# A change to a kernel

A Trainium2 kernel in Tile. Each change is traced through the code before it is run; then its result is given, and at the end why.

## The inputs

From the reference program:

~~~python
D_MODEL = 1024
BATCH = 1
SEQ = 256
DEPTH = 2
GRID_W = 64
CTX_LEN = 256
EPS = 1e-6
F32 = jnp.float32
D_MIX = D_MODEL
N_MIXERS = 4
D_GROUP = D_MIX // N_MIXERS
HY_ORDER = 2
HY_HEADS = 4
HY_SHORT = 3
HY_EMB = 33
HY_BANDS = (HY_EMB - 1) // 2
HY_FFN = 64
HY_TARGET = 1e-2
HY_FAST_PCT = 0.3
HY_SLOW_PCT = 1.5
GM_CHUNK = 128
GM_HEADS = 4
CV_WIDTH = 31
CV_GROUPS = 4
MLA_HEADS = 4
MLA_NOPE = 64
MLA_ROPE = 32
MLA_V = 64
MLA_Q_RANK = 192
MLA_KV_RANK = 128
ROPE_BASE = 10000.0
ATTN_BLOCK = 128
N_EXPERTS = 16
N_EXPERT_GROUPS = 4
EXPERTS_PER_GROUP = N_EXPERTS // N_EXPERT_GROUPS
TOP_K = 2
GROUP_SCORE_TOPK = 2
D_EXPERT = 512
HY_COLS = (HY_ORDER + 1) * D_GROUP
GM_COLS = 2 * D_GROUP
CV_COLS = 2 * D_GROUP
MQ_COLS = MLA_Q_RANK
MKV_COLS = MLA_KV_RANK + MLA_ROPE
HY_OFF = 0
GM_OFF = HY_OFF + HY_COLS
CV_OFF = GM_OFF + GM_COLS
MQ_OFF = CV_OFF + CV_COLS
MKV_OFF = MQ_OFF + MQ_COLS
IN_COLS = MKV_OFF + MKV_COLS
kernel_name = "hybrid_hymba_flow_block"
~~~

The reference program's inputs, by name, type and shape:

~~~text
x: float32 [1, 256, 1024]
c: float32 [1, 1024]
ctx: float32 [1, 256, 1024]
c_ctx: float32 [1024]
ada_w: float32 [2, 1024, 6144]
ada_b: float32 [2, 6144]
norm1_g: float32 [2, 1024]
norm2_g: float32 [2, 1024]
w_in: float32 [2, 1024, 2144]
hy_short_w: float32 [2, 3, 768]
hy_short_b: float32 [2, 768]
hy_f_w1: float32 [2, 33, 64]
hy_f_b1: float32 [2, 64]
hy_f_freq: float32 [2, 64]
hy_f_w2: float32 [2, 64, 64]
hy_f_b2: float32 [2, 64]
hy_f_w3: float32 [2, 64, 1024]
hy_bias: float32 [2, 2, 256]
gm_ln_g: float32 [2, 256]
gm_ln_b: float32 [2, 256]
gm_ws: float32 [2, 4, 128, 128]
gm_bs: float32 [2, 4, 128]
cv_dw_w: float32 [2, 31, 256]
cv_dw_b: float32 [2, 256]
cv_ln_g: float32 [2, 256]
cv_ln_b: float32 [2, 256]
mla_qa_norm: float32 [2, 192]
w_uq: float32 [2, 192, 384]
mla_kva_norm: float32 [2, 128]
w_ukv: float32 [2, 128, 512]
mix_norm_g: float32 [2, 1024]
w_out: float32 [2, 1024, 1024]
w_router: float32 [1024, 16]
router_bias: float32 [16]
exp_w_gate: float32 [2, 16, 1024, 512]
exp_w_up: float32 [2, 16, 1024, 512]
exp_w_down: float32 [2, 16, 512, 1024]
final_norm_g: float32 [1024]
~~~

## The kernel

This version passes the check below. Parts that the changes do not touch are left out, as marked.

~~~python
import math
from contextlib import ExitStack
import numpy as np
import concourse.bass as bass
import concourse.tile as tile
from concourse import mybir
from concourse._compat import with_exitstack
F32 = mybir.dt.float32
F32R = mybir.dt.float32r
I32 = mybir.dt.int32
AF = mybir.ActivationFunctionType
OP = mybir.AluOpType
AX = mybir.AxisListType
ET = mybir.EngineType
PSUM = bass.MemoryType.PSUM
DRAM = bass.MemoryType.DRAM
D = 1024
L = 256
NE = 16
EPS = 1e-6
CH = 2048
RING = 2
ARING = 3
WIDE, MOST = (3, 5), (1, 99)
BANKS = {"tp": 1, "md": 1, "pj": 2, "sc": 2, "ob": 2}
ORDER = (0, 1, 6, 7, 4, 5, 2, 3)
MANUAL = {ET.PE}
SLOTS = (24, 24)
# ... lines 29 to 35 stand in the diff
MAGIC = 12582912.0
PI_IN = 3.1415925
T_CONST, T_CONST2 = 9.0, 17.0
T_X = (14.3, 15.8, 22.0, 23.5)
T_ADA = (7.5, 13.0, 20.5, 26.0, 29.0, 32.0, 38.0, 41.0)
def _offsets(parts):
    at, out = 0, {}
    for name, n in parts:
        out[name] = (at, n)
        at += n
    return out, at
CONST, NCONST = _offsets([
    ("ident", 128), ("ones", 128), ("sel", 2), ("df", 1024),
    ("di", 1024), ("cosq", 256), ("sinq", 256), ("ktab", 512), ("upper", 128), ("gblk", 128), ("rep", 128),
    ("iota", 128), ("iota2", 256), ("slot", 3), ("spare", 1), ("tid", 4), ("stk", 16), ("wg", 4), ("low", 16), ("gsel", 2),
])
NFIRST, NLATE = CONST["df"][0], CONST["di"][0]
FCONST, NFCONST = _offsets([("kx0", 256), ("ki0", 256), ("dec", 512)])
PAR, NPAR = _offsets([
    ("hsw", 18), ("hsb", 6), ("hyb", 4), ("cvw", 62), ("cvb", 2), ("cvg", 2), ("cvl", 2),
# ... lines 56 to 63 left out
TURNS = [4 * (p % 4) + 3 - p // 4 for p in range(NE)]
class Loom:
    def __init__(self):
        self.t, self.tasks, self.events, self.spent = 0.0, [], {}, 0.0
    def add(self, gen, rank):
        self.tasks.append([rank, len(self.tasks), gen, self.t, None])
    def fire(self, name, delay=0.0):
        self.events[name] = self.t + self.spent + delay
    def run(self, until=None):
        while self.tasks and until not in self.events:
            best, soonest = None, None
            for task in self.tasks:
                at = task[3]
                if task[4] is not None:
# ... lines 78 to 80 left out
                if soonest is None or at < soonest:
                    soonest = at
                if at <= self.t + 1e-9 and (best is None or task[:2] < best[:2]):
                    best = task
            if best is None:
                assert soonest is not None, [(x[0], x[4]) for x in self.tasks]
# ... lines 87 to 100 left out
def hybrid_block_kernel(ctx: ExitStack, tc: tile.TileContext, xin, const, fconst, par, fpar, misc, fng,
                        ada, win, wout, exps, out, dump=None, upto=99):
    nc = tc.nc
    P = 128
    kc = ctx.enter_context(tc.tile_pool(name="kc", bufs=1))
    ring = ctx.enter_context(tc.tile_pool(name="ring", bufs=1))
    psp = ctx.enter_context(tc.tile_pool(name="psp", bufs=1, space=PSUM))
    drp = ctx.enter_context(tc.tile_pool(name="drp", bufs=1, space=DRAM))
    def right(name, bufs=1):
        return tc.tile_pool(name=name, bufs=bufs, side="right")
    def bank(tag="tp"):
        return psp.tile([P, 512], F32, name="b_" + tag, tag=tag, bufs=BANKS[tag])
    class Ring:
        def __init__(self, pool, size, tag=None):
            self.pool, self.size, self.tag, self.users, self.tiles = pool, size, tag, [], []
        def next(self, n, again):
            self.users.append(n)
            i = (len(self.users) - 1) % self.size
            if self.tag is None:
                return self.pool[i]
            if again and len(self.tiles) >= self.size:
                self.tiles.append(self.tiles[-self.size])
            else:
                self.tiles.append(self.pool.tile([P, CH], F32, name="w", tag=self.tag, bufs=self.size))
            return self.tiles[-1]
    class Stream:
# ... lines 127 to 132 left out
        def pump(self, most=1 << 30):
            while self.emitted < len(self.plan) and most:
# ... lines 135 to 137 left out
                for n, r in enumerate(self.rings if kind == "exp" else self.rings[:1]):
                    old = r.users[-r.size] if len(r.users) >= r.size else -1
                    turn = TURNS.index(a // 6) if kind == "exp" and not l else 0
                    if old in self.released and not (n == 0 and turn == NE - 1):
                        free.append((-1 if n == 0 else old, n))
# ... lines 143 to 146 left out
                self.loads.append((w[:, :ap.shape[1]], ap))
# ... lines 148 to 150 left out
        def take(self, *spec):
            assert self.plan[self.taken] == spec, (self.plan[self.taken], spec)
            self.taken += 1
            return self.held.pop(self.taken - 1)
# ... lines 155 to 175 left out
    for l in range(2):
        main.plan += [("win", l, q) for q in range(9)] + [("wout", l, q) for q in range(4)]
        main.plan += [("exp", l, 6 * e + q) for e in TURNS for q in range(6)]
    loom = Loom()
    def mm(out_, lhsT, rhs, **kw):
# ... lines 181 to 184 left out
        tiles = (4 if cols <= 32 else 2 if cols <= 64 else 1) if "tile_position" in kw else 1
# ... lines 186 to 190 left out
    def transpose(out_, in_, idn):
        loom.spent += 0.215
        nc.tensor.transpose(out_, in_, idn)
    def open_wide(l, size):
        pool = ctx_wide.enter_context(tc.tile_pool(name=f"wide{l}", bufs=size))
        main.rings.append(Ring(pool, size, "w"))
        if l:
            main.rings.append(Ring(ring, ARING, "m"))
# ... lines 199 to 207 left out
    def C(name, a=0, b=None):
        at, n = CONST[name]
        return cst[:, at + a:at + (n if b is None else b)]
    def MS(name, a=0, b=None):
        at, n = MISC[name]
        return msc[:, at + a:at + (n if b is None else b)]
    ident = C("ident")
    ones = C("ones")
# ... lines 216 to 219 left out
    def inv_sqrt(pool, src, n, tag):
        r = tag if pool is None else pool.tile([P] + list(src.shape[1:]), F32, name=tag)
# ... lines 222 to 226 left out
    def copy(dst, src):
        rr["n"] += 1
        if rr["n"] % 2:
            nc.scalar.activation(dst, src, AF.Copy)
        else:
            nc.vector.tensor_copy(dst, src)
    rowp = ctx.enter_context(tc.tile_pool(name="rowp", bufs=2))
    rp = ctx.enter_context(tc.tile_pool(name="rp", bufs=1))
    def mod_cols(l, a, tag="md"):
# ... lines 236 to 238 left out
        for k in range(8):
            g = k % 4
            mm(b[32 * g:32 * g + 32, :L], lhsT=sT[:, k, :], rhs=w[:, k * L:(k + 1) * L],
               start=(k < 4), stop=(k >= 4), tile_position=(0, 32 * g))
# ... lines 243 to 246 left out
        else:
            nc.scalar.activation(r, b[:, :L], AF.Copy)
        yield 1.2
        b = bank(tag)
        for q in range(2):
            mm(b[:, 2 * q:2 * q + 2], lhsT=r[:, q * P:(q + 1) * P], rhs=C("sel"), start=True, stop=True)
# ... lines 253 to 266 left out
    def bcast(v, h, c):
        b = bank("ob")
        for q in range(4):
            nc.tensor.matmul(b[:, q * P:(q + 1) * P], lhsT=v[:, 4 * h + q, c:c + 1].to_broadcast([P, P]), rhs=ident,
                             start=True, stop=True)
        return b
    hbuf = drp.tile([512, D], F32, name="hbuf")
    kbuf = drp.tile([P, 5, 512], F32, name="kbuf")
    sums = drp.tile([1280, 512], F32, name="sums")
    xres, norms = {}, []
    fcs = {}
    def spectra(l, slot, KS):
# ... lines 279 to 300 left out
        ks = [slot("ks").rearrange("p (o c) -> p o c", o=2) for _ in range(2)]
        kd = [slot("kd").rearrange("p (o c) -> p o c", o=2) for _ in range(2)]
        ka = []
        for o in range(2):
            for tt in range(2):
                b = bank("sc")
# ... lines 307 to 315 left out
                ka.append(a)
                nc.vector.tensor_tensor(ks[tt][:, o], k[:, 0], k[:, 1], op=OP.add)
                nc.gpsimd.tensor_tensor(kd[tt][:, o], k[:, 0], k[:, 1], op=OP.subtract)
# ... lines 319 to 322 left out
        nb = bank("sc")
# ... lines 324 to 330 left out
        b = bank("sc")
        for j in range(4):
            mm(b[:, j * P:(j + 1) * P], lhsT=rn4[:, j:j + 1].to_broadcast([P, P]), rhs=ident, start=True, stop=True)
        rn = slot("rn")
        nc.scalar.activation(rn, b, AF.Copy)
        yield 0.8
        def spectrum(i, mat, src):
            b = bank("sc")
# ... lines 339 to 343 left out
        for m in range(2):
            spectrum(m, lambda tt: C("df", tt * 512 + m * P, tt * 512 + (m + 1) * P), ks)
# ... lines 346 to 355 left out
    def mix(l):
        T = 4 if l == 0 else 2
        N = T * P
        S = N // L
        hp = late_ctx.enter_context(right(f"hp{l}"))
        wp = late_ctx.enter_context(right(f"wp{l}", 2))
        with ExitStack() as vctx:
# ... lines 363 to 376 left out
            if l == 0:
                for t in range(4):
                    xres[t] = xp.tile([P, D], F32, name=f"x{t}")
# ... lines 380 to 427 left out
            def norm():
# ... lines 429 to 451 left out
                for i in range(4):
                    if l == 0:
                        yield f"mod{4 + i}"
                    bs_ = []
# ... lines 456 to 493 left out
            def mm3(dst, lhs, rhs, first, last, shared=False):
                for i, (a, b_) in enumerate(((0, 0), (1, 0), (0, 1))):
                    mm(dst, lhsT=lhs[a], rhs=rhs[b_], start=first and i == 0, stop=last and i == 2,
                       skip_group_check=shared)
# ... lines 498 to 532 left out
            def short(i):
                def f(b):
# ... lines 535 to 537 left out
                    nc.scalar.activation(z, p, AF.Identity, bias=R("hsb", i, i + 1),
                                         scale=R("hsw", i * 3 + 1, i * 3 + 2))
# ... lines 540 to 630 left out
            def attention():
# ... lines 632 to 674 left out
                for m in range(2):
                    q = slot("qn")
                    copy(q[:, :N], qproj(m, N)[:, :N])
                    qn.append(q)
                    yield 0.3
                b = qproj(2, N)
                nc.vector.tensor_mul(qr[:, :L], b[:, :L], C("cosq"))
                if l == 0:
                    nc.scalar.activation(qr[:, L:], b[:, L:N], AF.Copy)
# ... lines 684 to 686 left out
                nc.vector.tensor_mul(t1[:, :L], b2[:, :L], C("sinq"))
                nc.vector.tensor_add(qr[:, :L], qr[:, :L], t1[:, :L])
                yield 1.5
                ob = [bank("ob") for _ in range(2)]
                def unit(s, h, qt):
# ... lines 692 to 694 left out
                    b = bank("sc")
# ... lines 696 to 698 left out
                    mm(b[:, :nk], lhsT=qr[32 * h:32 * h + 32, q0:q0 + P], rhs=krp[32 * h:32 * h + 32, k0:],
                       start=False, stop=True, tile_position=(32 * h, 0))
                    mx = sm.tile([P, 3], F32, name="mx", bufs=6)
# ... lines 702 to 704 left out
                    nc.scalar.activation(p[:, :nk], b[:, :nk], AF.Exp, bias=mx[:, 0:1], scale=QSCALE,
# ... lines 706 to 710 left out
                    for k in range(nk // P):
                        transpose(b[:, k * P:(k + 1) * P], p[:, k * P:(k + 1) * P], ident)
                    pT = slot("pT")
                    copy(pT[:, :nk], b[:, :nk])
                    yield 1.5
                    for k in range(nk // P):
                        kk = k0 // P + k
                        mm(ob[h // 2][64 * (h % 2):64 * (h % 2) + 64, q0:q0 + P],
                           lhsT=va[kk // 2][:, (kk % 2) * L + h * 64:(kk % 2) * L + (h + 1) * 64],
                           rhs=pT[:, k * P:(k + 1) * P], start=(k == 0), stop=(k == nk // P - 1),
                           tile_position=(0, 64 * (h % 2)))
                jobs = [(s, h, qt) for s in range(S) for h in range(4) for qt in range(2)]
                live = []
                while jobs or live:
                    if jobs and len(live) < 2:
                        live.append([unit(*jobs.pop(0)), loom.t])
# ... lines 727 to 738 left out
                for i in range(2):
                    y = slot("ya")
                    copy(y[:, :N], ob[i][:, :N])
                    ya.append(y)
# ... lines 743 to 745 left out
            def hyena():
# ... lines 747 to 749 left out
                for o in range(2):
                    u = []
                    for tt in range(2):
                        b = bank()
                        for s in range(S):
                            for i in range(2):
                                transpose(b[:, s * L + i * P:s * L + (i + 1) * P],
                                          cur[i][:, s * L + tt * P:s * L + (tt + 1) * P], ident)
                        t_ = slot("u")
                        copy(t_[:, :N], b[:, :N])
                        u.append(t_)
                    yield 1.2
                    Y = {}
                    def KB(i):
                        return KS[i][:, o * L:(o + 1) * L][:, None, :].to_broadcast([P, S, L])
                    for m in range(2):
                        U = []
                        for f in (m, 2 + m):
                            b = bank("sc")
                            for tt in range(2):
                                mm(b[:, :N], lhsT=C("df", tt * 512 + f * P, tt * 512 + (f + 1) * P),
                                   rhs=u[tt][:, :N], start=(tt == 0), stop=(tt == 1))
                            U.append(b)
                        kr, ki, kx = KB(m), KB(2 + m), KB(m if m else 4)
                        for dst, ka, kb, sign in ((m, kr, ki, OP.subtract), (2 + m, ki, kx, OP.add)):
# ... lines 775 to 786 left out
                    for i in range(2):
                        b = bank("sc")
                        for s in range(S):
                            for j, m in enumerate((0, 2, 1, 3)):
                                mm(b[:, s * L:(s + 1) * L], lhsT=Y[m][:, s * L + i * P:s * L + (i + 1) * P],
                                   rhs=C("di", m * L, (m + 1) * L), start=(j == 0), stop=(j == 3))
# ... lines 793 to 799 left out
            def conv_out(i):
# ... lines 801 to 803 left out
                mm(b[:, :N], lhsT=C("gblk"), rhs=a, start=True, stop=True)
# ... lines 805 to 809 left out
                for t in range(T):
                    mm(b[:, 2 * t:2 * t + 2], lhsT=sq[:, t * P:(t + 1) * P], rhs=C("gsel"), start=True, stop=True)
# ... lines 812 to 817 left out
                for t in range(T):
                    mm(b[:, t * P:(t + 1) * P], lhsT=rx[:, t].rearrange("p g c -> p (g c)"), rhs=ident,
                       start=True, stop=True)
                nc.vector.tensor_mul(a, a, b[:, :N])
                nc.scalar.activation(a, a, AF.Silu, bias=R("cvl", i, i + 1), scale=R("cvg", i, i + 1))
# ... lines 823 to 828 left out
            def spatial():
                yield "gv1"
                vn = []
                for m in range(T // 2):
                    v2 = slot("vn")
                    nc.scalar.activation(v2, vb[m], AF.Gelu_apprx_tanh)
                    for t in range(2):
# ... lines 836 to 841 left out
                        nc.vector.tensor_scalar(v, v, mv[:, 0:1], r, op0=OP.subtract, op1=OP.mult)
                        nc.vector.tensor_tensor(v, v, R("glg"), op=OP.mult)
                        nc.vector.tensor_tensor(v, v, R("glb"), op=OP.add)
                    vn.append(v2)
# ... lines 846 to 848 left out
                gs = [bank("pj") for _ in range(2)]
                for t in range(T):
                    for h in range(4):
                        mm(gs[h // 2][64 * (h % 2):64 * (h % 2) + 64, t * P:(t + 1) * P],
                           lhsT=vn[t // 2][:, (t % 2) * L + h * 64:(t % 2) * L + (h + 1) * 64],
                           rhs=R("ws", h * P, (h + 1) * P), start=True, stop=True, tile_position=(0, 64 * (h % 2)))
# ... lines 855 to 862 left out
            def group(g, ys):
                r = yield from tok_inv([[(y, P, N) for y in ys]], L, "ry")
                b = tok_bcast(r, 0, N)
                for i in range(2):
                    if dump is not None:
                        dump(f"raw{l}_{g}_{i}", ys[i][:, :N])
# ... lines 869 to 886 left out
            with tc.manual_schedule(engines=MANUAL):
                loom.run("h")
            with tc.manual_schedule(engines={ET.PE}):
# ... lines 890 to 899 left out
            for k in ORDER:
                y = ys32[k]
                nc.scalar.activation(yh[:, k, :N], y[:, :N], AF.Copy)
                nc.vector.tensor_tensor(yl[:, k, :N], y[:, :N], yh[:, k, :N].bitcast(F32), op=OP.subtract)
            vctx.close()
            hx = hf = None
            if l:
                hp2 = ctx_wide.enter_context(tc.tile_pool(name="hx", bufs=1))
                hx = [hp2.tile([P, T, D], F32R, name=n) for n in ("hxh", "hxl")]
                hx.append(hp2.tile([P, T, 4, BLK], F32R, name="ohf"))
                hf2 = hp.tile([P, 2, CH], F32, name="hf2", tag="hl")
                hf = hf2[:, 0].rearrange("p (t d) -> p t d", t=T)
            def spare():
                main.rings.append(Ring(wp, 2, "ws"))
                for tag in ("hh", "hl")[:2 - l]:
                    w2 = hp.tile([P, 2, CH], F32, name="w2", tag=tag)
                    main.rings.append(Ring([w2[:, 0], w2[:, 1]], 2))
                main.pump(MOST[l])
            if l:
                at = CONST["df"][0]
                main.rings.append(Ring([hf2[:, 1], cst[:, at:at + CH]], 2))
            wide = open_wide(l, WIDE[l])
            if l == 0:
                hx = wide.tile([P, 2, CH], F32, name="hold", bufs=1)
            with tc.manual_schedule(engines={ET.PE, ET.Pool}):
                return project(l, T, S, yh, yl, split, mm3, hx, hf, hp, spare)
    def four_onehots(dst, pd, g):
        for t in range(dst.shape[1]):
            nc.vector.tensor_tensor(dst[:, t], C("iota")[:, None, :BLK].to_broadcast([P, 4, BLK]),
                                    pd[:, t].rearrange("p (i r) -> p i r", r=4)[:, :, 3 - g:4 - g].to_broadcast([P, 4, BLK]),
                                    op=OP.is_equal)
    def four_fetch(dst, hx, oh, parts):
        T = oh.shape[1]
        for q in parts:
            b = bank("ob")
            for k in range(2):
                at = (2 * q + k) * P
                for i in range(2 * T):
                    nc.tensor.matmul(b[:, k * 256:(k + 1) * 256], lhsT=hx[i % 2][:, i // 2, at:at + P],
                                     rhs=oh[:, i // 2].rearrange("p i s -> p (i s)"), start=(i == 0), stop=(i == 2 * T - 1))
            copy(dst[q // 2][:, q % 2 * 2:q % 2 * 2 + 2].rearrange("p k i s -> p (k i s)"), b)
    def project(l, T, S, yh, yl, split, mm3, hx, hf, hp, spare):
        N = T * P
        V = nc.vector
        with ExitStack() as pctx:
            sb = pctx.enter_context(right(f"sb{l}"))
            ar = sb.tile([P, 8, 2], F32, name="ar")
# ... lines 947 to 950 left out
            wra = sb.tile([P, S, 8, 32], F32, name="wra")
            sw = sb.tile([P, S, 16], F32, name="sw")
            b = bank()
            for c in range(S):
                V.tensor_tensor(wra[:, c], wr, ar[:, :, c:c + 1].to_broadcast([P, 8, 32]), op=OP.mult)
                for k in range(8):
                    nc.tensor.matmul(b[:, c * 16:(c + 1) * 16], lhsT=mT[l][:, 3, k, c:c + 1].to_broadcast([P, P]),
                                     rhs=wr[:, k, :16], start=(k == 0), stop=(k == 7))
            V.tensor_copy(sw.rearrange("p c e -> p (c e)"), b[:, :16 * S])
            a2, s2 = [[hx[:, i, c * D:(c + 1) * D] if l == 0 else xres[2 + i] for c in range(S)] for i in range(2)]
            ssq = sb.tile([P, T, 4], F32, name="ssq")
            lg = bank("md")
            if hf is None:
                hf = sb.tile([P, T, D], F32, name="hf")
            def remaining():
                for a in (ada_first + ada_rest)[24 - KEEP:]:
                    yield from mod_cols(1, a, "pj")
                    yield
                main.rings.append(Ring(ring, ARING, "m"))
                main.pump()
            late_mods = remaining() if l == 0 else iter(())
# ... lines 972 to 978 stand in the diff
                    V.tensor_mul(o, bs_[t // 2][:, (t % 2) * L:(t % 2 + 1) * L], g1[:, t // 2])
                    (nc.gpsimd if t % 2 and q < 3 else V).tensor_tensor(xres[t][:, qs], xres[t][:, qs], o, op=OP.add)
                    nc.scalar.activation(sb.tile([P, L], F32, name="junk"), xres[t][:, qs], AF.Square,
# ... lines 982 to 1005 stand in the diff
                for c in range(S):
                    for j in range(2):
                        at = c * L + j * P
                        nc.tensor.matmul(b[:, at:at + P], lhsT=mT[l][:, 2, 2 * q + j, c:c + 1].to_broadcast([P, P]),
                                         rhs=ident, start=True, stop=True)
# ... lines 1011 to 1016 stand in the diff
                        ts_ = slice(t * P, (t + 1) * P)
# ... lines 1018 to 1026 stand in the diff
                        copy(s2[c][:, q * 512:(q + 1) * 512], bcast(mT[l][:, 3], q, c))
# ... lines 1028 to 1048 stand in the diff
                                 start=True, stop=True)
            for t in range(T):
# ... lines 1051 to 1069 stand in the diff
            above, tied = rt("above", 64), rt("tied", 64)
            for dst, op in ((above, OP.is_gt), (tied, OP.is_equal)):
                V.tensor_tensor(dst.rearrange("p t (g i j) -> p (t g) i j", i=4, j=4),
                                q4[:, :, None, :].to_broadcast([P, 4 * T, 4, 4]),
                                q4[:, :, :, None].to_broadcast([P, 4 * T, 4, 4]), op=op)
            V.tensor_tensor(tied.rearrange("p t (g m) -> p (t g) m", m=16), tied.rearrange("p t (g m) -> p (t g) m", m=16),
                            C("low")[:, None, :].to_broadcast([P, 4 * T, 16]), op=OP.mult)
            V.tensor_tensor(above, above, tied, op=OP.add)
            rank, top, gs = rt("rank", 16), rt("top", 16), rt("gs", 4)
            V.tensor_reduce(rank.rearrange("p t e -> p (t e)"), above.rearrange("p t (m j) -> p (t m) j", j=4),
                            axis=AX.X, op=OP.add)
            V.scalar_tensor_tensor(top, rank, 2.0, sel, op0=OP.is_lt, op1=OP.mult)
            V.tensor_reduce(gs.rearrange("p t g -> p (t g)"), top.rearrange("p t (g e) -> p (t g) e", e=4),
                            axis=AX.X, op=OP.add)
            red, mg = rt("red", 1), rt("mg", 4)
            V.tensor_reduce(red, gs, axis=AX.X, op=OP.max)
            V.tensor_tensor(mg, gs, red.to_broadcast([P, T, 4]), op=OP.is_equal)
            V.tensor_tensor(mg, mg, C("wg")[:, None, :].to_broadcast([P, T, 4]), op=OP.mult)
            V.tensor_reduce(red, mg, axis=AX.X, op=OP.max)
            V.tensor_tensor(mg, mg, red.to_broadcast([P, T, 4]), op=OP.is_equal)
            oh = [rt("oh1", 16), rt("oh2", 16)]
            M = rt("M", 16)
            for dst, at, op in ((M, 2.0, OP.is_lt), (oh[0], 0.0, OP.is_equal), (oh[1], 1.0, OP.is_equal)):
                V.scalar_tensor_tensor(dst.rearrange("p t (g e) -> p (t g) e", e=4),
                                       rank.rearrange("p t (g e) -> p (t g) e", e=4), at,
                                       mg.rearrange("p t g -> p (t g)")[:, :, None].to_broadcast([P, 4 * T, 4]),
                                       op0=op, op1=OP.mult)
            b = bank()
            Mf = M.rearrange("p t e -> p (t e)")
            nc.tensor.matmul(b[:, :T * 16], lhsT=C("upper"), rhs=Mf, start=True, stop=False)
# ... lines 1100 to 1106 stand in the diff
                V.tensor_reduce(gw[:, :, k:k + 1], tmp, axis=AX.X, op=OP.add)
            V.tensor_tensor(red, gw[:, :, 0:1], gw[:, :, 1:2], op=OP.add)
            V.reciprocal(red, red)
            V.tensor_tensor(gw, gw, red.to_broadcast([P, T, 2]), op=OP.mult)
            rk = []
            tid = C("tid")[:, :T]
            for k in range(2):
                r = rt(f"rk{k}", 2 - l, 16, pool=rp)
                V.tensor_tensor(r[:, :, 0], oh[k], gw[:, :, k:k + 1].to_broadcast([P, T, 16]), op=OP.mult)
# ... lines 1116 to 1144 stand in the diff
                    q = sb.tile([P, P], F32, name="q1h", tag="q1h", bufs=4)
                    V.tensor_scalar(q, C("iota"), pk[:, t, k:k + 1], None, op0=OP.is_equal)
                    nc.tensor.matmul(b[:, :16 * (2 - l)], lhsT=q, rhs=rk[k][:, t].rearrange("p a e -> p (a e)"),
                                     start=(t == 0 and k == 0), stop=(t == T - 1 and k == 1))
            idx = rp.tile([P, 17], I32, name="idx", tag="idx")
            if l == 0:
                to_index(idx[:, :16], b[:, 16:32], P, 16, sb)
                V.tensor_copy(idx[:BLK, 16:17], idx[BLK:, TURNS[0]:TURNS[0] + 1])
            gc = rp.tile([P, 2, 16], F32, name="gc", tag="gc")
            V.tensor_copy(gc[BLK:, 0], b[:BLK, :16])
            V.tensor_copy(gc[BLK:, 1], b[BLK:, :16])
            h0 = None
            if l == 0:
                h0 = rp.tile([P, 8, BLK], F32, name="h0", tag="h0")
                for j in range(2):
                    b = bank("ob")
                    r = slice(64 * j, 64 * j + 64)
                    for k in range(4):
                        nc.tensor.transpose(b[:, k * BLK:(k + 1) * BLK], g[r, k * P:(k + 1) * P], ident[r, r])
                    copy(h0[:, 4 * j:4 * j + 4].rearrange("p k s -> p (k s)"), b[:, :4 * BLK])
            b2 = bank()
            for t in range(T):
                nc.tensor.matmul(b2[:, :16], lhsT=ones, rhs=M[:, t], start=(t == 0), stop=(t == T - 1))
            cnt = rp.tile([P, 16], I32, name="cnt", tag="cnt")
            V.tensor_copy(cnt, b2[:, :16])
            if dump is not None:
                dump(f"sc{l}", sc.rearrange("p t e -> p (t e)"))
                dump(f"gw{l}", gw.rearrange("p t e -> p (t e)"))
                dump(f"M{l}", Mf)
        return dict(cnt=cnt, idx=idx, gc=gc, pd=pd, pk=pk, rk=rk, hx=hx, h0=h0, hp=hp)
    def to_index(dst, src, n, w, pool):
        e = pool.tile([P, w], F32, name="ixe")
        nc.vector.tensor_scalar(e[:n], src, 0.0, 1e6, op0=OP.is_equal, op1=OP.mult)
        nc.vector.scalar_tensor_tensor(dst, src, -1.0, e[:n], op0=OP.add, op1=OP.add)
    sT = kc.tile([P, 8, 32], F32, name="sT")
    xp = ctx.enter_context(tc.tile_pool(name="xp", bufs=1))
    def moe(l, cnt, idx, gc, pd, pk, rk, hx, h0, hp):
        T = 4 if l == 0 else 2
        N = T * P
        S = N // L
        V = nc.vector
        with ExitStack() as mctx:
            ep = mctx.enter_context(right(f"ep{l}"))
            ew = mctx.enter_context(right(f"ew{l}", 2))
# ... lines 1189 to 1198 left out
            AT = [rowp.tile([P, 4, 64], F32, name="rows") for _ in range(2)]
            OT = [ew.tile([P, N], F32R, name=f"ohT{i}", bufs=1) for i in range(2 + l)]
            ST = [[ew.tile([P, 512], F32R, name=f"st{i}{h}", bufs=1) for h in range(2)] for i in range(2 * l)]
            if l == 0:
# ... lines 1203 to 1207 left out
                for o in OT:
                    nc.scalar.activation(o.rearrange("p (a b) -> p a b", b=P), C("iota")[:, None, :].to_broadcast([P, 4, P]),
                                         AF.Copy, scale=0.0)
            pdT = ew.tile([16, N], F32R, name="pdT", bufs=1)
            pick = ew.tile([16, 16], F32R, name="pick", bufs=1)
            nc.scalar.activation(pick, ident[:16, :16], AF.Copy)
            b = bank()
            for t in range(T):
                nc.tensor.transpose(b[:16, t * P:(t + 1) * P], pd[:, t], ident)
            nc.scalar.activation(pdT, b[:16, :N], AF.Copy)
            def half_rows(ix, n, w, name):
                f = ew.tile([P, w], F32, name="rwf", tag="rwf" + name)
                V.tensor_scalar(f[:n], ix, C("spare")[:n], 2.0, op0=OP.min, op1=OP.mult)
                rows = []
                for i in range(n // BLK):
# ... lines 1223 to 1225 left out
                    rows.append(r)
# ... lines 1227 to 1233 left out
            def fill(g, ix):
                nc.gpsimd.indirect_dma_start(out=g, out_offset=None, in_=hbuf[:, :],
                                             in_offset=bass.IndirectOffsetOnAxis(ap=ix, axis=0),
                                             bounds_check=N - 1, oob_is_err=False)
            def count(e):
                return nc.values_load(cnt[0:1, e:e + 1], engines=[ET.Pool], min_val=0, max_val=N)
            def gather(p):
                e = TURNS[p]
                with tc.If(count(e) > BLK) as branch:
                    fill(G[p % 2], idx[:, e:e + 1])
                with branch.Else():
                    fill(G[p % 2][:BLK], idx[:BLK, e:e + 1])
            if l == 0:
                rows = half_rows(idx[:, :16], P, 16, "s")
                fill(G[1], idx[:, TURNS[1]:TURNS[1] + 1])
                with tc.If(count(TURNS[0]) > BLK):
                    fill(X[BLK:], idx[:BLK, 16:17])
                gather(2)
                main.rings.append(Ring([hx[:, 0], hx[:, 1]], 2))
# ... lines 1253 to 1256 left out
            def gates():
                b = bank("ob")
                for h in range(2):
                    for q in range(4):
                        nc.tensor.matmul(b[64 * h:64 * h + 64, q * P:(q + 1) * P],
                                         lhsT=mT[l][:, 5, 4 * h + q, 0:1].to_broadcast([P, 64]), rhs=ident,
                                         start=True, stop=True, tile_position=(0, 64 * h))
                V.tensor_copy(g2f, b)
            def onehot(e, cols, off=None, name=None, into=None):
                qs = []
                for t in range(T):
                    q = into[t] if into else ew.tile([P, cols.shape[1]], F32R, name=f"{name}{t}", bufs=1)
                    if off is None:
                        V.tensor_scalar(q, cols, pd[:, t, e:e + 1], None, op0=OP.is_equal)
                    else:
                        V.tensor_scalar(q, cols, off, pd[:, t, e:e + 1], op0=OP.add, op1=OP.is_equal)
                    qs.append(q)
                return qs
            def to_slots(h, b):
                copy(h.rearrange("p k s -> p (k s)"), b)
            def fetch(oh):
                h = rp.tile([P, 8, BLK], F32, name="hO", tag="h0")
                for j in range(4):
                    b = bank("ob")
                    for k in range(2):
                        at = (2 * j + k) * P
                        for i in range(2 * T):
                            nc.tensor.matmul(b[:, k * 256:(k + 1) * 256], lhsT=hx[i % 2][:, i // 2, at:at + P],
                                             rhs=oh[i // 2], start=(i == 0), stop=(i == 2 * T - 1))
                    copy(h[:, 2 * j:2 * j + 2], b.rearrange("p (k s) -> p k s", s=256)[:, :, :BLK])
                return h
            def turn(g, s0, n, part=None, h=None, tag="ob", b=None):
                if h is None:
                    h = rp.tile([P, 8, n], F32, name="hO", tag="h0")
                step = 512 // n
                for j in range(0, 8, step) if part is None else [4 * part]:
                    b = bank(tag) if b is None else b
                    for k in range(step):
                        nc.tensor.transpose(b[:, k * n:(k + 1) * n], g[s0:s0 + n, (j + k) * P:(j + k + 1) * P],
                                            ident[s0:s0 + n, s0:s0 + n])
                    if part is None:
                        to_slots(h[:, j:j + step], b)
                    else:
                        nc.scalar.activation(h[:, j:j + step].rearrange("p k s -> p (k s)"), b, AF.Copy)
                return h
            def mm_in(w, h, s0=0, tag="pj", between=None, b=None, ks=range(8)):
                b = bank(tag) if b is None else b
                for k in ks:
                    if between:
                        between(k)
                    for j in range(2):
                        at = (k % 2) * D + j * 512
                        x = h[k // 4][:, k % 4] if isinstance(h, list) else h[:, k, s0:s0 + BLK]
                        nc.tensor.matmul(b[64 * j:64 * j + 64], lhsT=x,
                                         rhs=w[k // 2][:, at:at + 512],
                                         start=(k == 0), stop=(k == 7), tile_position=(0, 64 * j))
# ... lines 1313 to 1317 left out
            def spin(a, aT):
                b = bank()
                for f in range(4):
                    nc.tensor.transpose(b[:, f * 64:(f + 1) * 64], a[64:, f * P:(f + 1) * P], ident[64:, 64:])
                nc.scalar.activation(aT.rearrange("p f s -> p (f s)"), b[:, :256], AF.Copy)
                return aT
            def mm_out(w, aT, b=None, between=None):
                b = bank("ob") if b is None else b
                for f in range(4):
                    if between:
                        between(f)
                    for j in range(2):
                        at = (f % 2) * D + j * 512
                        nc.tensor.matmul(b[64 * j:64 * j + 64], lhsT=aT[:, f, :], rhs=w[4 + f // 2][:, at:at + 512],
                                         start=(f == 0), stop=(f == 3), tile_position=(0, 64 * j))
                return b
            def where(e, o, slot, tag="tp", b=None):
                b = bank(tag) if b is None else b
                nc.tensor.matmul(b[:, :N], lhsT=pick[:, e:e + 1].to_broadcast([16, P]), rhs=pdT, start=True, stop=True)
                V.tensor_scalar(o, b[:, :N], slot, None, op0=OP.is_equal)
                return o
            def parts(b, st):
# ... lines 1340 to 1342 left out
                for h in range(2):
                    a, o = slice(64 * h, 64 * h + 64), slice(64 - 64 * h, 128 - 64 * h)
                    nc.scalar.activation(st[h][a], b[a], AF.Copy)
                    V.tensor_tensor(st[h][o], b[a], st[h][a].bitcast(F32), op=OP.subtract)
                return st
            def add(*blocks, only=None, last=False, banks=None):
                for t in range(T) if only is None else only:
                    for h in range(2):
                        cs = slice(h * 512, (h + 1) * 512)
                        b = banks[h] if banks else bank("ob")
# ... lines 1353 to 1355 left out
                        if last:
                            pool = h and t < T - 1
                            y = AM[2] if pool and t % 2 == 0 else HE[1].rearrange("p k s -> p (k s)")[:, cs]
                            V.tensor_mul(y, b, g2[t // 2][:, cs])
                            (nc.gpsimd if pool else V).tensor_tensor(xres[t][:, cs], xres[t][:, cs], y, op=OP.add)
                        else:
                            y = xres[t] if l else ACC[t]
                            V.tensor_tensor(y[:, cs], b, y[:, cs], op=OP.add)
            def block(e, w, h, gate, slot, a, aT, st, o, last=False, row=None):
                if row is None:
                    where(e, o, slot)
                b = mm_out(w, spin(act(mm_in(w, h, tag="md" if l else "tp"), gate, a), aT), bank("ob"))
                if row is None:
# ... lines 1369 to 1371 left out
            def overflow(e, w, cv, start, *temp, last=False, into=None):
                off = ew.tile([P, 1], F32, name="off", tag="off")
                V.memset(off, float(start))
                def another():
                    b = bank()
                    for t in range(T):
                        for k in range(2):
                            q = ew.tile([P, P], F32, name="q1h", tag="q1h", bufs=1 if l else 4)
                            V.tensor_scalar(q, C("iota2", 0, P), off, pk[:, t, k:k + 1], op0=OP.add, op1=OP.is_equal)
# ... lines 1381 to 1385 left out
                    V.tensor_tensor(at, off, C("slot", 0, 1), op=OP.add)
                    if l:
                        hh = fetch(onehot(e, C("iota2"), off, into=into))
                    else:
                        ix = ew.tile([BLK, 1], I32, name="ixo", tag="ixo")
                        to_index(ix, b[:BLK, 1:2], BLK, 1, ew)
                        fill(X[:BLK], ix)
# ... lines 1393 to 1404 left out
            def third():
                p3 = ew.tile([P, 4, 2], F32, name="p3", tag="p3", bufs=1)[:, :T]
                V.tensor_scalar(p3, pk, float(-P), None, op0=OP.add)
                b = bank()
                for t in range(T):
                    for k in range(2):
                        yield
                        q = ew.tile([P, P], F32, name="q1h", tag="q1h", bufs=4)
                        V.tensor_scalar(q[:, :BLK], C("iota", 0, BLK), p3[:, t, k:k + 1], None, op0=OP.is_equal)
# ... lines 1414 to 1420 left out
            PE_ = {ET.PE}
            engs = [ET.PE, ET.DVE, ET.Activation, ET.Pool, ET.SP]
            w = aT = owed = None
            def turn_0(p, e, cv, w, b0):
# ... lines 1425 to 1429 left out
                if start:
                    more = third()
                    b0 = mm_in(w, h0, between=lambda k: k > 2 and (next(more, None), next(more, None)))
                    b = bank("ob")
                    for k in range(8):
                        nc.tensor.transpose(b[:, k * BLK:(k + 1) * BLK], X[BLK:, k * P:(k + 1) * P], ident[BLK:, BLK:])
# ... lines 1436 to 1439 left out
                if last:
                    ST.append([ew.tile([P, 512], F32R, name=f"st{h}", tag="y") for h in range(2)])
# ... lines 1442 to 1444 left out
                    for i in range(2):
                        nc.scalar.activation(more[i].rearrange("p (a b) -> p a b", b=P), C("iota")[:, None, :].to_broadcast([P, 4, P]),
                                             AF.Copy, scale=0.0)
                    more = more, OT[1]
                temp = AM[1], AT[1], more[0], OT[1]
                with tc.If(count(e) > P):
                    fill(X[:BLK], ix3[:, e:e + 1])
# ... lines 1452 to 1666 left out
    with tc.tile_pool(name="fin", bufs=2) as fp:
# ... lines 1668 to 1728 left out
    put("iota2", np.tile(np.arange(128) % 64, (128, 2)) + 64 * (np.arange(256) >= 128))
# ... lines 1730 to 1824 left out
def kernel(**inputs):
# ... lines 1826 to 1832 left out
    for name in _INS:
        v = packed[name]
        arrays[f"in_{name}_dram"] = v
        args.append(nc.dram_tensor(f"in_{name}_dram", v.shape, _mybir.dt.from_np(v.dtype), kind="ExternalInput").ap())
    args.append(nc.dram_tensor("out_0_dram", (1, L, D), F32, kind="ExternalOutput").ap())
# ... lines 1838 to 1841 left out
~~~

## The check

Each version is built for the chip and then run in the instruction-level simulator with its race detector on. The run must end, and the outputs must be finite and agree with the reference within bounds. A version can fail by a data race, a semaphore race, a deadlock, NaN or inf, wrong values, a read of memory that it has not written, or a refusal by the build. The simulator fills memory that was never written with NaN and refuses most reads of bytes that still belong to an earlier tile. Tile gives a tile its slot at its first write; tiles of one tag take their slots in the order in which the code first writes them, while other ready work may be reordered; a deadlock over slots is found when the kernel is built.

## Change 1, to the kernel above

~~~diff
--- before.py
+++ after.py
@@ -29,7 +29,6 @@
 BLK = 64
 HEAD = 2
 KEEP = 2
-FILL = (0, 0, 2, 9)
 QSCALE = 1.0 / math.sqrt(96.0)
 TWO_PI_HI = 6.28125
 TWO_PI_LO = 2.0 * math.pi - 6.28125
@@ -972,7 +971,7 @@
             def fill(n=1):
                 for _ in range(n):
                     next(late_mods, None)
-            def after(q, bs_, g1):
+            def residual(q, bs_, g1):
                 qs = slice(q * L, (q + 1) * L)
                 for t in range(T):
                     o = sb.tile([P, L], F32, name="o", bufs=2)
@@ -982,24 +981,30 @@
                                          accum_out=ssq[:, t, q:q + 1])
                 for t in range(T):
                     nc.gpsimd.tensor_tensor(hf[:, t, qs], xres[t][:, qs], a2[t // 2][:, qs], op=OP.mult)
-                for j in range(2):
-                    k = 2 * q + j
-                    b = bank("ob")
-                    for t in range(T):
-                        nc.tensor.transpose(b[:, t * P:(t + 1) * P], xres[t][:, k * P:(k + 1) * P], ident)
-                    hk = sb.tile([P, N], F32, name="hk", tag="hk", bufs=2)
-                    V.tensor_copy(hk, b[:, :N]) if q == 3 else copy(hk, b[:, :N])
-                    g = 32 * (k % 4)
-                    for c in range(S):
-                        cs = slice(c * L, (c + 1) * L)
-                        nc.tensor.matmul(lg[g:g + 32, cs], lhsT=wra[:, c, k, :], rhs=hk[:, cs],
-                                         start=(k < 4 and c == 0), stop=(k >= 4 and c == S - 1), tile_position=(0, g),
-                                         skip_group_check=True)
+            def turned(k):
+                b = bank("ob")
+                for t in range(T):
+                    nc.tensor.transpose(b[:, t * P:(t + 1) * P], xres[t][:, k * P:(k + 1) * P], ident)
+                hk = sb.tile([P, N], F32, name="hk", tag="hk", bufs=2)
+                if k == 6:
+                    V.tensor_copy(hk, b[:, :N])
+                elif k == 7:
+                    nc.scalar.activation(hk, b[:, :N], AF.Copy)
+                else:
+                    copy(hk, b[:, :N])
+                return hk
+            def logits(k, hk):
+                g = 32 * (k % 4)
+                for c in range(S):
+                    cs = slice(c * L, (c + 1) * L)
+                    nc.tensor.matmul(lg[g:g + 32, cs], lhsT=wra[:, c, k, :], rhs=hk[:, cs],
+                                     start=(k < 4 and c == 0), stop=(k >= 4 and c == S - 1), tile_position=(0, g),
+                                     skip_group_check=True)
             def rt(name, *shape, pool=sb):
                 return pool.tile([P, 4] + list(shape), F32, name=name, tag=name)[:, :T]
-            late = None
             for q in range(4):
                 w = main.take("wout", l, q)
+                hks = []
                 bs_ = [bank(("pj", "sc")[q % 2]) for _ in range(T // 2)]
                 g1 = sb.tile([P, S, L], F32, name="g1", bufs=2)
                 b = bank()
@@ -1011,6 +1016,12 @@
                 copy(g1.rearrange("p c d -> p (c d)"), b[:, :S * L])
                 pieces = [split(w[:, kh * D:(kh + 1) * D]) for kh in range(2)]
                 for j, kk in enumerate(ORDER):
+                    if q and j in (4, 5):
+                        hk = turned(2 * q + j - 6)
+                    if q and j in (5, 6):
+                        logits(2 * q + j - 7, hks.pop(0))
+                    if q and j in (4, 5):
+                        hks.append(hk)
                     wh, wl = pieces[kk // 4]
                     ks = slice((kk % 4) * L, (kk % 4 + 1) * L)
                     for t in range(T):
@@ -1018,9 +1029,8 @@
                         mm3(bs_[t // 2][:, (t % 2) * L:(t % 2 + 1) * L], (yh[:, kk, ts_], yl[:, kk, ts_]),
                             (wh[:, ks], wl[:, ks]), j == 0 and t % 2 == 0, j == 7 and t % 2 == 1, True)
                 main.done()
-                if late:
-                    after(*late)
-                late = q, bs_, g1
+                if q < 3:
+                    residual(q, bs_, g1)
                 if q < 2:
                     for c in range(S):
                         copy(a2[c][:, q * 512:(q + 1) * 512], bcast(ar, q, c))
@@ -1028,21 +1038,32 @@
             spare()
             sc = rt("sc", 16)
             nc.scalar.activation(sc[:, 0, 0:1], half, AF.Sigmoid)
+            pctx.enter_context(tc.manual_schedule(engines={ET.PE, ET.Pool, ET.DVE, ET.Activation}))
             fill(1)
-            after(*late)
-            fill(FILL[0])
+            residual(q, bs_, g1)
             if dump is not None:
                 for t in range(T):
                     dump(f"xmid{l}_{t}", xres[t])
+            hks = [turned(6), turned(7)]
             ss = rt("ss2")
             V.tensor_reduce(ss, ssq, axis=AX.X, op=OP.add)
             r2 = inv_sqrt(sb, ss, D, "r2")
+            for j in range(2):
+                logits(6 + j, hks[j])
             lgs = sb.tile([P, N], F32, name="lgs", tag="hk", bufs=2)
-            i = V.tensor_copy(lgs, lg[:, :N])
-            if l:
-                with tc.issue_after(i.ins):
-                    V.scalar_tensor_tensor(hf[:, 0], hf[:, 0], r2[:, 0:1], s2[0], op0=OP.mult, op1=OP.add)
-            fill(FILL[1])
+            nc.scalar.activation(lgs, lg[:, :N], AF.Copy)
+            def normed(t):
+                V.scalar_tensor_tensor(hf[:, t], hf[:, t], r2[:, t:t + 1], s2[t // 2], op0=OP.mult, op1=OP.add)
+                if l == 0:
+                    nc.sync.dma_start(hbuf[t * P:(t + 1) * P, :], hf[:, t])
+                else:
+                    nc.scalar.activation(hx[0][:, t], hf[:, t], AF.Copy)
+                if dump is not None:
+                    dump(f"hf{l}_{t}", hf[:, t])
+            def rest_of(t):
+                V.tensor_tensor(hx[1][:, t], hf[:, t], hx[0][:, t].bitcast(F32), op=OP.subtract)
+            normed(0)
+            normed(1)
             b = bank()
             for t in range(T):
                 nc.tensor.matmul(b[:, t * 16:(t + 1) * 16], lhsT=lgs[:, t * P:(t + 1) * P], rhs=C("stk"),
@@ -1051,19 +1072,9 @@
                 V.scalar_tensor_tensor(sc[:, t], b[:, t * 16:(t + 1) * 16], r2[:, t:t + 1], sw[:, t // 2],
                                        op0=OP.mult, op1=OP.add)
             nc.scalar.activation(sc, sc, AF.Sigmoid)
-            fill(FILL[2])
-            for t in range(T):
-                if t or l == 0:
-                    nc.scalar.activation(hf[:, t], hf[:, t], AF.Copy, scale=r2[:, t:t + 1])
-                    nc.gpsimd.tensor_tensor(hf[:, t], hf[:, t], s2[t // 2], op=OP.add)
-                if l == 0:
-                    nc.sync.dma_start(hbuf[t * P:(t + 1) * P, :], hf[:, t])
-            for t in range(T):
-                if l:
-                    nc.scalar.activation(hx[0][:, t], hf[:, t], AF.Copy)
-                    nc.gpsimd.tensor_tensor(hx[1][:, t], hf[:, t], hx[0][:, t].bitcast(F32), op=OP.subtract)
-                if dump is not None:
-                    dump(f"hf{l}_{t}", hf[:, t])
+            fill(2)
+            if l:
+                rest_of(0)
             sel = rt("sel", 16)
             V.tensor_tensor(sel, sc, MS("rb")[:, None, :].to_broadcast([P, T, 16]), op=OP.add)
             q4 = sel.rearrange("p t (g e) -> p (t g) e", e=4)
@@ -1100,7 +1111,26 @@
             for d in range(1, T):
                 nc.tensor.matmul(b[:, d * 16:T * 16], lhsT=ones, rhs=Mf[:, :(T - d) * 16], start=False,
                                  stop=(d == T - 1))
-            fill(FILL[3])
+            pd, pos = rt("pd", 16, pool=rp), rt("pos", 16)
+            V.tensor_scalar(pd, M, 1.0, 1e6, op0=OP.subtract, op1=OP.mult)
+            if l:
+                rest_of(1)
+            else:
+                normed(2)
+                normed(3)
+            bv = b[:, :T * 16].rearrange("p (t e) -> p t e", e=16)
+            V.tensor_tensor(pd, pd, bv, op=OP.add)
+            if l:
+                hx.insert(2, hf.rearrange("p t (k i s) -> p (t k) i s", i=4, s=BLK))
+                four_onehots(hx[3], pd, 0)
+            else:
+                bf = bank("sc")
+                for t in range(T):
+                    oh0 = sb.tile([P, BLK], F32, name="oh0", bufs=3)
+                    V.tensor_scalar(oh0, C("iota2", 0, BLK), pd[:, t, TURNS[0]:TURNS[0] + 1], None, op0=OP.is_equal)
+                    for j in range(2):
+                        nc.tensor.matmul(bf[64 * j:64 * j + 64], lhsT=oh0, rhs=hf[:, t, j * 512:(j + 1) * 512],
+                                         start=(t == 0), stop=(t == T - 1), tile_position=(0, 64 * j))
             tmp, gw = rt("tmp", 16), rt("gw", 2)
             for k in range(2):
                 V.tensor_tensor(tmp, oh[k], sc, op=OP.mult)
@@ -1116,29 +1146,16 @@
                 if l == 0:
                     nc.gpsimd.tensor_tensor(r[:, :, 1], oh[k], tid[:, :, None].to_broadcast([P, T, 16]), op=OP.mult)
                 rk.append(r)
-            pd, pos = rt("pd", 16, pool=rp), rt("pos", 16)
-            V.tensor_scalar(pd, M, 1.0, 1e6, op0=OP.subtract, op1=OP.mult)
-            bv = b[:, :T * 16].rearrange("p (t e) -> p t e", e=16)
-            V.tensor_tensor(pd, pd, bv, op=OP.add)
-            if l:
-                hx.insert(2, hf.rearrange("p t (k i s) -> p (t k) i s", i=4, s=BLK))
-                four_onehots(hx[3], pd, 0)
-                four_fetch([hx[2][:, :4], hx[2][:, 4:]], hx, hx[3], range(4))
-            else:
-                bf = bank("sc")
-                for t in range(T):
-                    q = sb.tile([P, BLK], F32, name="oh0", bufs=3)
-                    V.tensor_scalar(q, C("iota2", 0, BLK), pd[:, t, TURNS[0]:TURNS[0] + 1], None, op0=OP.is_equal)
-                    for j in range(2):
-                        nc.tensor.matmul(bf[64 * j:64 * j + 64], lhsT=q, rhs=hf[:, t, j * 512:(j + 1) * 512],
-                                         start=(t == 0), stop=(t == T - 1), tile_position=(0, 64 * j))
             pk = rt("pk", 2, pool=rp)
             for k in range(2):
                 V.tensor_tensor(tmp, oh[k], bv, op=OP.mult)
                 V.tensor_reduce(pk[:, :, k:k + 1], tmp, axis=AX.X, op=OP.add)
-            if l == 0:
+            if l:
+                four_fetch([hx[2][:, :4], hx[2][:, 4:]], hx, hx[3], range(4))
+            else:
                 g = sb.tile([P, 512], F32, name="g0", tag="hk", bufs=2)
                 nc.scalar.activation(g, bf, AF.Copy)
+            fill(9)
             b = bank()
             for t in range(T):
                 for k in range(2):
~~~

### Trace

1. Hunks in order.
- Hunk 1 removes `FILL`.
- Hunk 2 renames `after` to `residual`.
- Hunk 3 splits off `turned(k)` (bank "ob", tag "hk" bufs=2) and `logits(k, hk)` (bank "md", `lg`); adds `hks = []` per q.
- Hunk 4 calls `turned`/`logits` inside the `ORDER` loop.
- Hunk 5 calls `residual(q, ...)` at once for q < 3.
- Hunk 6 opens a `manual_schedule` on PE, Pool, DVE, ACT; `residual(3)`, `turned(6)`, `turned(7)`, `logits`, `lgs` on ACT; defines `normed`, `rest_of`.
- Hunk 7 drops the old hf loops; `fill(2)`, `rest_of(0)`.
- Hunk 8 moves `pd`, `four_onehots` and the `bf` matmuls up; renames `q` to `oh0`.
- Hunk 9 moves `four_fetch` after `pk`; adds `fill(9)`.

2. In-loop indices, q=1. j=4: `turned(2+4-6)` = turned(0), no logits, append. j=5: turned(1), `logits(2+5-7)` = logits(0) with popped hk0, append hk1. j=6: logits(1) pops hk1. q=2 gives k=2,3; q=3 gives k=4,5; after the loop 6,7. Every pop finds one entry, and all eight k are covered in order.

3. Is xres final when transposed? `turned(k)` reads columns k·128..(k+1)·128. k=0,1 is columns 0..255, which `residual(0)` updates at the end of q=0. k=4,5 is columns 512..767, from `residual(2)` at the end of q=2. k=6,7 follow `residual(q, ...)` after the loop. Is `q` still 3 there? Between the loop and that call stand `spare()`, `rt` and the Sigmoid; `fill` binds `_`; the loop `for c in range(S)` binds c. So q=3, with the last `bs_` and `g1`.

4. Accumulation in `lg`. Quadrant g=0 gets k=0 (c=0 start, c=1 no start), then k=4. The Trainium skill, "PSUM — Partial Sum Buffer", states that a start clears the bits of the whole bank on the written quadrants only, and that a later matmul overwrites where the bit is clear. So k=0, c=1 overwrites columns 256..511, and k=4 adds onto both halves. The interleaved `mm3` writes go to "pj"/"sc" tiles and the transposes to "ob" tiles, different banks from "md". `remaining()` passes "pj" to `mod_cols`, so `fill` does not take the "md" slot while `lg` is live.

5. Slots of "hk" (2). hk0 at j=4, hk1 at j=5; hk2 at q=2, j=4 needs hk0's slot, freed by logits(0) in q=1. hk6 and hk7 need the slots of hk4 and hk5, read in q=3. `lgs` needs hk6's slot: `logits(6)` is written before the `lgs` copy, and that copy depends on both logits anyway. `g` (l=0) needs hk7's slot, freed by logits(7); `lgs` holds the other. No third live tile.

6. Slots of "ob" (2), "pj", "sc". Each `turned` bank is freed by its own copy, written directly after. `bcast` banks are consumed by `copy` at once. For l=0, `bs_` for q+2 reuses the banks of q, freed by `V.tensor_mul` in `residual(q)`, now earlier in the code than before. `fill(1)` takes "pj" from q=2, released in `residual(2)`; q=3 holds "sc", released in `residual(3)` before `bf` is written.

7. Does `residual(q)` read `a2` before its writer? It runs `tensor_tensor(hf[:, t, qs], xres[t][:, qs], a2[t // 2][:, qs])`. The writer is `copy(a2[c][:, q * 512:(q + 1) * 512], bcast(ar, q, c))` under `if q < 2`. In the old code `after(*late)` at iteration 1 handled block 0, reading columns 0..255, written at the end of iteration 0. In the new code the order at the end of q=0 is `main.done()`, `residual(0)`, then the copy into `a2[c][:, 0:512]`. So `residual(0)` reads `a2[..][:, 0:256]` before the line that writes it. Tile records dependencies in code order, so the copy becomes a write after that read and waits for it: the bad order holds on every schedule.

8. The other trips. q=1 reads columns 256..511, written at the end of q=0: sound. q=2 reads 512..767 and q=3 reads 768..1023, both written at the end of q=1: sound. Only q=0 is hit.

9. What lies in those bytes? For l=0, `a2[c] = hx[:, 0, c*D:(c+1)*D]`, and `hx = wide.tile([P, 2, CH], name="hold", bufs=1)` is created directly before `return project(...)`. In `project`, `a2, s2` are slices of it, and its only printed writers are the two `copy` lines after `residual`. The lines left out at 947 to 950 stand between `ar` and `wra`, before the slices are formed. So at `residual(0)` of l=0 the tile "hold" has had no write. For l=1, `a2` is `xres[2]`, which holds layer-0 values, so that read would be finite and wrong; l=0 runs first.

10. How does it surface? The GpSimd instruction reads `hold[:, 0, 0:256]` and `hold[:, 0, 1024:1280]`. The pool `wide0` is opened after `ring`, `rp`, `xp` and while earlier scoped pools have come and gone; where it lands cannot be formed from the printed lines. If the bytes still belong to an earlier tile the simulator refuses the read; if they are fresh they hold NaN, which, if the read is let through, enters `hf[:, t, 0:256]`, then `hbuf`, the gathers and the expert matmuls. A slot is given at first write, and this tile is read first, so the builder may also object to it. All three begin at the same read of unwritten memory.

11. Remaining places. `normed(t)` runs once per t: 0,1 always, 2,3 for l=0 (T=4) before the `bf` matmuls read `hf`; `s2` is complete after q=1. It computes hf·r2 + s2, equal to the removed ACT scale plus Pool add. For l=1, `rest_of(0)` and `rest_of(1)` follow the `hx[0]` copies and precede `hx.insert(2, ...)`, so indices 0 and 1 are as intended, and both read `hf` before `four_fetch` overwrites it. `rest_of` writes F32R from DVE, the same form as the `yl` and `st` subtracts; its inputs start at partition 0. `lgs` on ACT reads PSUM, which is legal.

12. The "tp" bank. `bv` is read by the `pd` add and both `pk` products before the next `b = bank()`; `fill(9)` uses "pj". `four_onehots` reads `pd` after its add. The `manual_schedule` entered on `pctx` nests in the caller's; with program order on four engines, every slot waited on in steps 5 and 6 is freed by an earlier line, so no cycle forms there. Whether nesting is accepted the Trainium skill does not say.

13. Weighing. One fault is certain on every schedule: `residual(0)` in layer 0 reads `a2`, a slice of "hold", ahead of the copy that fills it. It comes early in the first `project`, before the layer-1 wrong values it also causes. A build objection is possible but rests on unseen behaviour; NaN in `hf` is the alternative if the read is let through. The forecast is a failure on the read of memory not yet written.

Verdict before the run: it reads memory that it has not written, or goes out of bounds (chance of passing: 3 in 100).

### Result

The version read memory that it had not written, or went out of bounds.

~~~text
RuntimeError: Attempt to read data for sbuf tensor hold_2709 (id: 369) accessed memory that's uninitialized
~~~

## Trying a fix

Step 7 found this fault, and step 9 its layer: hold_2709 is the "hold" tile behind a2 at l=0, and the uninitialized access is residual(0)'s Pool multiply. The repair writes both column blocks before residual(q), which also cures the stale xres[2] read at l=1.

~~~diff
--- before.py
+++ after.py
@@ -1030,10 +1030,10 @@
                             (wh[:, ks], wl[:, ks]), j == 0 and t % 2 == 0, j == 7 and t % 2 == 1, True)
                 main.done()
-                if q < 3:
-                    residual(q, bs_, g1)
                 if q < 2:
                     for c in range(S):
                         copy(a2[c][:, q * 512:(q + 1) * 512], bcast(ar, q, c))
                         copy(s2[c][:, q * 512:(q + 1) * 512], bcast(mT[l][:, 3], q, c))
+                if q < 3:
+                    residual(q, bs_, g1)
             spare()
             sc = rt("sc", 16)
~~~

At q=0 columns 0 to 511 of a2 are now written before residual(0) reads 0 to 255, and the q=1 copies complete the rest. The broadcasts take only "ob" banks that their own copies free, and nothing in them waits on residual(q), so no cycle arises. No tile is added. The remaining risk is a later fault, hidden so far, in the manual schedule over four engines or in the reordered tail. Chance of passing: 82 in 100.

The patched version passed the check.

The run confirms that placing both copies above `residual(q, bs_, g1)` lets the version pass; it was not run on a chip. The patch cures the fault: the first read of `a2` now follows its writer. `residual` still runs in its own trip, so no part of the change is given up. The layer-1 cure rests on the code, since no run isolated it, and no hunk is proven alone. The printed code shows no other place to mend.

## Why change 1 failed

Dependencies follow the order of the lines, so a read placed above its writer gets no wait on it. The rule comes from how Tile records accesses. Before the change, `after(*late)` ran one trip late: block 0 was handled at q=1, after the copies of q=0. On a chip the same order would form `hf[:, t, 0:256]` from stale SBUF bytes, which would reach `hbuf` and the experts (not run).

The trace in hindsight. Step 7 decided it, and step 9 holds for layer 0. Step 9 rested partly on left-out lines for the claim that "hold" had no earlier writer; the message bears that out. The result settles step 10: the build accepted the kernel and the simulator refused the read as uninitialized. The patched version keeps the nested `manual_schedule` and passed, so the doubt of step 12 about nesting is closed. The wrong values in layer 1 were not seen in a run, since layer 0 stopped first.

To carry over. When a call that was delayed by one loop trip is pulled into its own trip, list every tile it reads and check, from the first trip on, that the writer of the bytes read in that trip still comes before the call, also where that writer stands later in the same loop body.
